# A change to a kernel

A Trainium2 kernel in Tile. Each change is traced through the code before it is run; then its result is given, and at the end why.

## The inputs

From the reference program:

~~~python
D_MODEL = 1024
BATCH = 1
SEQ = 1024
DEPTH = 2
HEAD_DIM = 64
NSA_HEADS = 4
NSA_KV_HEADS = 1
CMP_LEN = 32
CMP_STRIDE = 16
CMP_HIDDEN = 128
SEL_BLOCK = 64
SEL_TOP = 16
NSA_WINDOW = 512
MLA_HEADS = 4
MLA_Q_RANK = 256
MLA_KV_RANK = 128
MLA_NOPE = 64
MLA_ROPE = 32
MLA_V = 64
ROPE_THETA = 10000.0
SWA_HEADS = 8
SWA_KV_HEADS = 1
SWA_WINDOW = 128
REL_BUCKETS = 32
REL_MAX_DIST = 512
N_BIAS_HEADS = NSA_HEADS + SWA_HEADS
Q_BLOCK = 128
NORM_EPS = 1e-6
NEG = -1e30
BIG = 1e9
W_A = NSA_HEADS * HEAD_DIM
W_B = MLA_HEADS * MLA_V
W_C = SWA_HEADS * HEAD_DIM
D_MIX = W_A + W_B + W_C
A_Q = NSA_HEADS * HEAD_DIM
A_KV = 6 * NSA_KV_HEADS * HEAD_DIM
A_GATE = 3 * NSA_HEADS
B_CQ = MLA_Q_RANK
B_CKV = MLA_KV_RANK
B_KR = MLA_ROPE
C_Q = SWA_HEADS * HEAD_DIM
C_KV = 2 * SWA_KV_HEADS * HEAD_DIM
IN_SIZES = (A_Q, A_KV, A_GATE, B_CQ, B_CKV, B_KR, C_Q, C_KV, D_MIX)
D_IN = A_Q + A_KV + A_GATE + B_CQ + B_CKV + B_KR + C_Q + C_KV + D_MIX
_drawn_inputs = setup_inputs
def setup_inputs(seed: int = 0) -> dict:
    key = jax.random.key(seed)
    ks = jax.random.split(key, 14)
    f32 = jnp.float32
    def nrm(k, shape, scale):
        return jax.random.normal(k, shape, f32) * scale
    return {
        'x': nrm(ks[0], (BATCH, SEQ, D_MODEL), 1.0),
        'w_in': nrm(ks[1], (DEPTH, D_MODEL, D_IN), D_MODEL ** -0.5),
        'w_out': nrm(ks[2], (DEPTH, D_MIX, D_MODEL), D_MIX ** -0.5),
        'norm_pre': 1.0 + nrm(ks[3], (DEPTH, D_MODEL), 0.05),
        'norm_post': 1.0 + nrm(ks[4], (DEPTH, D_MODEL), 0.05),
        'cmp_pos': nrm(ks[5], (DEPTH, 2, CMP_LEN, HEAD_DIM), 0.1),
        'cmp_w1': nrm(ks[6], (DEPTH, 2, CMP_LEN * HEAD_DIM, CMP_HIDDEN), (CMP_LEN * HEAD_DIM) ** -0.5),
        'cmp_w2': nrm(ks[7], (DEPTH, 2, CMP_HIDDEN, HEAD_DIM), CMP_HIDDEN ** -0.5),
        'mla_q_norm': 1.0 + nrm(ks[8], (DEPTH, MLA_Q_RANK), 0.05),
        'mla_w_uq': nrm(ks[9], (DEPTH, MLA_Q_RANK, MLA_HEADS * (MLA_NOPE + MLA_ROPE)), MLA_Q_RANK ** -0.5),
        'mla_kv_norm': 1.0 + nrm(ks[10], (DEPTH, MLA_KV_RANK), 0.05),
        'mla_w_ukv': nrm(ks[11], (DEPTH, MLA_KV_RANK, MLA_HEADS * (MLA_NOPE + MLA_V)), MLA_KV_RANK ** -0.5),
        'swa_sinks': nrm(ks[12], (DEPTH, SWA_HEADS), 0.5),
        'rel_bias': nrm(ks[13], (N_BIAS_HEADS, REL_BUCKETS), 0.5),
    }
def setup_inputs(seed=0):
    import zlib
    import numpy as np
    out = dict(_drawn_inputs(seed))
    spreads = {}
    factors = {'mla_q_norm': 3.186, 'swa_sinks': 7.5}
    for name, (base, spread) in spreads.items():
        noise = np.random.default_rng([zlib.crc32(name.encode()), seed]).standard_normal(out[name].shape)
        drawn = base * np.exp(spread * noise) if base else spread * noise
        out[name] = __import__('jax').numpy.asarray(drawn.astype(out[name].dtype))
    for name, factor in factors.items():
        out[name] = (out[name] * factor).astype(out[name].dtype)
    return out
~~~

## The kernel

This version passes the check below. Parts that the changes do not touch are left out, as marked.

~~~python
import math
from contextlib import ExitStack
import numpy as np
import concourse.bass as bass
import concourse.tile as tile
from concourse import mybir
from concourse._compat import with_exitstack
from concourse.masks import make_identity
F16 = mybir.dt.float16
F32 = mybir.dt.float32
AF = mybir.ActivationFunctionType
OP = mybir.AluOpType
T = 1024
D = 1024
DEPTH = 2
NT = T // 128
KT = D // 128
EPS = 1e-6
SW = 256.0
SQ = 16.0
SP = 256.0
SM = 16.0
SEVAC = SQ / SW
ALPHA = 0.125 / (SQ * SQ)
ALPHA_B = 96.0 ** -0.5 / (SQ * SQ)
OSCALE = 1.0 / (SP * SQ)
NC_CMP = T // 16 - 1
MASKED = -1e30 / ALPHA
# ... lines 29 to 36 left out
L_ALL = O_M + 16 * L_M
def t5_bucket(dist):
    dist = np.maximum(dist, 0)
    large = 16 + (np.log(np.maximum(dist, 1).astype(np.float32) / np.float32(16))
                  / np.float32(math.log(512 / 16)) * np.float32(16)).astype(np.int32)
    return np.where(dist < 16, dist, np.minimum(large, 31))
def bucket_rows():
# ... lines 44 to 48 left out
    rows = np.zeros((33, L_ALL), np.float32)
    col = 0
    for d, ok in ((d_a, d_a >= 0), (d_w, d_w < 512), (d_c, (d_c >= 0) & (d_c < 128)), (d_m, d_m >= 0)):
        r = np.where(ok, t5_bucket(d), 32)
        rows[r, col + np.arange(d.size)] = 1.0
        col += d.size
    return rows
def rope_rows():
    half = 16
    inv = np.float32(10000.0) ** (-np.arange(half, dtype=np.float32) / np.float32(half))
    ang = (np.arange(T, dtype=np.float32)[:, None] * inv[None, :]).astype(np.float32)
    c = np.cos(ang.astype(np.float64)).astype(np.float32).T * np.float32(SEVAC)
    s = np.sin(ang.astype(np.float64)).astype(np.float32).T * np.float32(SEVAC)
# ... lines 62 to 67 left out
def row_mask():
    return (np.arange(128) >= 31).astype(np.float32).reshape(128, 1)
@with_exitstack
def trunk(ctx, tc, a, out):
    nc = tc.nc
    pool = ctx.enter_context(tc.tile_pool(name="sb", bufs=1))
    psum = ctx.enter_context(tc.tile_pool(name="ps", bufs=1, space=bass.MemoryType.PSUM))
    uid = [0]
    def sb(shape, dtype, tag, bufs=1):
        uid[0] += 1
        return pool.tile(shape, dtype, tag=tag, name=f"{tag}_{uid[0]}", bufs=bufs)
    def view(base, off, shape, dtype):
        size = math.prod(shape[1:])
        v = base[:shape[0], off:off + (size if dtype == F32 else size // 2)]
        if dtype != F32:
            v = v.bitcast(dtype)
        if len(shape) > 2:
# ... lines 85 to 91 stand in the diff
    def split(src, scale, hi, lo):
        nc.scalar.activation(hi, src, AF.Copy, scale=scale)
# ... lines 94 to 99 stand in the diff
    ones = sb([128, 128], F32, "ones")
    nc.vector.memset(ones, 1.0)
    half_neg = sb([128, 8], F32, "halfneg")
    nc.vector.memset(half_neg, -0.5)
    cstrip = sb([128, 128], F32, "cstrip")
    rmask = sb([128, 1], F32, "rmask")
    zero = sb([128, 1], F32, "zero")
    nc.vector.memset(zero, 0.0)
    rows_d = nc.dram_tensor("bias_rows", (12, L_ALL), F32, kind="Internal").ap()
    rep_a = nc.dram_tensor("bias_rows_a", (4, 128, O_C), F32, kind="Internal").ap()
# ... lines 110 to 115 stand in the diff
    def row_bc(src, l, n):
        return bass.AP(tensor=src.tensor, offset=src.offset + l * n, ap=[[0, 128], [1, n]])
    def rows_ap(h, off, ap):
        return bass.AP(tensor=rows_d.tensor, offset=rows_d.offset + h * L_ALL + off, ap=ap)
    def strip_ap(r, h, off, n):
        pitch = r.shape[2]
# ... lines 122 to 149 stand in the diff
        dma(relT[:32, :], a["relT"])
# ... lines 151 to 159 stand in the diff
                nc.tensor.matmul(p[:12, :m], relT, oh[:, s:s + m], start=True, stop=True)
                nc.vector.tensor_copy(rw[:, s:s + m], p[:12, :m])
            dma(rows_d[:, c0:c0 + n], rw[:, :n])
        for h in range(4):
# ... lines 164 to 175 stand in the diff
                c = (4 * h + k) * 128
                nc.tensor.transpose(p[:, k * 128:(k + 1) * 128], xn[:, c:c + 128], ident)
            split(p.rearrange("p (k t) -> p k t", k=4), 1.0, hT[:, 0, 4 * h:4 * h + 4, t * 128:(t + 1) * 128],
                  hT[:, 1, 4 * h:4 * h + 4, t * 128:(t + 1) * 128])
    def gates_of_layer0(hT):
        r = sb([128, 4128], F32, "R16")
# ... lines 182 to 194 stand in the diff
        w = wh.rearrange("p s (k c) -> p s k c", k=KT)
        for k in range(KT):
            for i, (x, y) in enumerate(HL):
                nc.tensor.matmul(p, w[:, x, k, sub * 128:(sub + 1) * 128], L.hT[:, y, k, c * 512:(c + 1) * 512],
                                 start=(k == 0 and i == 0), stop=(k == KT - 1 and i == 2))
    def by_token(L, wh, width, t, p):
        w = wh.rearrange("p s (k c) -> p s k c", k=KT)
        for k in range(KT):
            for i, (x, y) in enumerate(((0, 0), (1, 0), (0, 1))):
# ... lines 204 to 213 stand in the diff
        t = view(L.sz, 512 * (L.ntmp % 2), [128, 2, 512], F16)
        split(p, scale, t[:, 0], t[:, 1])
        return t
    def stack(L, p, dst, h, c):
        t = parts_of(L, p)
        cs = slice(c * 512, (c + 1) * 512)
        dma(dst[0:64, h, cs], t[:64, 0])
        dma(dst[64:128, h, cs], t[:64, 1])
        dma(dst[64:128, h + 1, cs], t[64:, 0])
        dma(dst[0:64, h + 1, cs], t[64:, 1])
    def rope_table(c):
        t = view(sb([128, D], F32, "x"), 0, [128, 2, 512], F32)
        dma(t, a["rope"][c])
        return t
    def turned(u, us, v, vs, table):
        t = view(sb([128, D], F32, "tmp"), 0, [128, 2, 512], F32)[us]
        nc.vector.tensor_tensor(t[:, 0], u[us], table[us, 0], op=OP.mult)
        nc.vector.tensor_tensor(t[:, 1], v[vs], table[vs, 1], op=OP.mult)
        nc.gpsimd.tensor_tensor(t[:, 0], t[:, 0], t[:, 1], op=OP.add)
        return t[:, 0]
    def latent_tile(L, p, n, xn):
        ss = sb([128, 1], F32, "ss", 3)
        nc.scalar.activation(xn, p, AF.Square, scale=1.0 / SW, accum_out=ss)
        rs = sb([128, 1], F32, "rs", 3)
        rstd_of(rs, ss, 1.0 / n, 1)
        nc.vector.tensor_scalar(xn, p, rs, 1.0 / SW, op0=OP.mult, op1=OP.mult)
    def gained(ps_, g, hi, lo):
        nc.scalar.activation(hi, ps_, AF.Copy, scale=g)
        nc.vector.scalar_tensor_tensor(lo, ps_, g, hi, op0=OP.mult, op1=OP.subtract)
    def compress(L, l, w0):
        xs = [view(L.r, 1040 * s, [128, 2, 16, 65], F16) for s in range(2)]
        pe = sb([128, 2, 16], F32, "pe")
        dma(pe, a["cmp_pos"][l])
        w2 = sb([128, 192], F32, "w2")
        dma(w2, a["cmp_w2"][l])
        for s in range(2):
            split(pe[:, s], SQ, xs[s][:, 0, :, 64], xs[s][:, 1, :, 64])
        for c in range(2):
            p = ps("J")
            project(L, w0, 1, c, p)
            for s in range(2):
                v = p[64 * s:64 * s + 64].rearrange("p (c j o) -> p o j c", j=8, o=2)
                for o in range(2):
# ... lines 257 to 262 stand in the diff
            w1 = split_w(l, 12 + s)
            p = ps("J")
            for j in range(16):
                for i, (x, y) in enumerate(HL):
                    nc.tensor.matmul(p[:, :65], w1[:, x, j * 128:(j + 1) * 128], xs[s][:, y, j, :],
                                     start=(j == 0 and i == 0), stop=(j == 15 and i == 2))
# ... lines 269 to 283 stand in the diff
        L.up = view(r, 2080, [128, 2, 1536], F16)
        L.xn = [view(r, 3616 + 256 * i, [128, 256], F32) for i in range(2)]
        L.V = sb([128, 2, NT, 192], F16, "V")
        L.G = sb([128, NT, 12], F32, "G")
        wv = split_w(l, 10)
        for t in range(NT):
            p = ps("J")
            by_token(L, wv, 204, t, p[:, :204])
            split(p[:, :192], SEVAC, L.V[:, 0, t], L.V[:, 1, t])
            nc.vector.tensor_copy(L.G[:, t], p[:, 192:204])
        w0 = split_w(l, 0)
        L.KA = sb([128, 2, 2, T], F16, "KA")
        for c in range(2):
            cs = slice(c * 512, (c + 1) * 512)
            p = ps("J")
            project(L, w0, 0, c, p)
            t = parts_of(L, p)
            for w in range(2):
                for half in range(2):
                    dma(L.KA[half * 64:half * 64 + 64, w, :, cs], t[w * 64:w * 64 + 64])
        compress(L, l, w0)
        nc.scalar.activation(L.G, L.G, AF.Sigmoid, scale=1.0 / SW)
        for h in range(4):
            nc.vector.tensor_mul(L.G[:, 0, 3 * h:3 * h + 1], L.G[:, 0, 3 * h:3 * h + 1], rmask)
        L.stC = view(sb([128, 2048], F32, "stC"), 0, [128, 8, 256], F32)
        for h in range(8):
            dma(L.stC[:, h], strip_ap(rep_c, h, 0, 256))
        L.nsink = sb([128, 8], F32, "nsink")
        dma(L.nsink, row_bc(a["sinks"], l, 8))
        nc.vector.tensor_scalar(L.nsink, L.nsink, -1.0, None, op0=OP.mult)
        L.gcols = sb([128, 3], F32, "gcols")
        dma(L.gcols, a["lat_norm"][l])
        L.w1 = split_w(l, 1)
        L.KC = sb([128, 2, T], F16, "KC")
        L.KB = sb([96, 4, 2, T], F16, "KB")
        for c in range(2):
            cs = slice(c * 512, (c + 1) * 512)
            table = rope_table(c)
            p = ps("J")
            project(L, L.w1, 0, c, p)
            split(p[:64], SEVAC, L.KC[:64, 0, cs], L.KC[:64, 1, cs])
            v = turned(p, slice(64, 96), p, slice(96, 128), table)
            split(v, 1.0, L.KB[64:96, 0, 0, cs], L.KB[64:96, 0, 1, cs])
# ... lines 327 to 334 stand in the diff
            for c in range(2):
                p = ps("J")
                project(L, w4, s, c, p)
                stack(L, p, L.QC, 2 * s, c)
    def second(L, l):
        up = L.up
        w1 = L.w1.rearrange("p s (k c) -> p s k c", k=KT)[:, :, :, 128:]
        for c in range(2):
            pt = ps("T")
            for t in range(4):
                p = ps("J")
                tok = slice((4 * c + t) * 128, (4 * c + t + 1) * 128)
                for k in range(KT):
                    for i, (x, y) in enumerate(((0, 0), (1, 0), (0, 1))):
                        nc.tensor.matmul(p[:, :128], L.hT[:, y, k, tok], w1[:, x, k],
                                         start=(k == 0 and i == 0), stop=(k == KT - 1 and i == 2))
                xn = L.xn[t % 2][:, :128]
                latent_tile(L, p[:, :128], 128, xn)
                nc.tensor.transpose(pt[:, t * 128:(t + 1) * 128], xn, ident)
                yield 1.4
            cs = slice(c * 512, (c + 1) * 512)
            gained(pt, L.gcols[:, 2:3], L.ckv[:, 0, cs], L.ckv[:, 1, cs])
        w5 = split_w(l, 5)
        for s in range(2):
            for c in range(2):
                p = ps("J")
                project(L, w5, s, c, p)
                stack(L, p, L.QC, 4 + 2 * s, c)
                yield 5.2
        for i in range(2):
            for c in range(2):
                cs = slice(c * 512, (c + 1) * 512)
                p = ps("J")
                for k, (x, y) in enumerate(HL):
                    nc.tensor.matmul(p, up[:, x, 1024 + i * 128:1024 + (i + 1) * 128], L.ckv[:, y, cs],
                                     start=(k == 0), stop=(k == 2))
                t = parts_of(L, p)
                for w in range(2):
                    dma(L.KB[:64, 2 * i + w, :, cs], t[w * 64:w * 64 + 64])
                yield 0.7
        L.VB = sb([128, 2, NT, 256], F16, "VB")
        for t in range(NT):
            p = ps("J")
            for k, (x, y) in enumerate(HL):
                nc.tensor.matmul(p[:, :256], L.ckv[:, y, t * 128:(t + 1) * 128], up[:, x, 1280:1536],
                                 start=(k == 0), stop=(k == 2))
            split(p[:, :256], SEVAC, L.VB[:, 0, t], L.VB[:, 1, t])
            yield 0.4
        w3 = split_w(l, 3)
        L.QB = sb([96, 4, 2, T], F16, "QB")
        nrm = L.nrm
        for c in range(2):
            cs = slice(c * 512, (c + 1) * 512)
            for t in range(4):
                p = ps("J")
                by_token(L, w3, 256, 4 * c + t, p[:, :256])
                latent_tile(L, p[:, :256], 256, L.xn[t % 2])
                pt = ps("T")
                for k in range(2):
                    nc.tensor.transpose(pt[:, k * 128:(k + 1) * 128], L.xn[t % 2][:, k * 128:(k + 1) * 128], ident)
                for k in range(2):
                    gained(pt[:, k * 128:(k + 1) * 128], L.gcols[:, k:k + 1],
                           nrm[:, 0, k, t * 128:(t + 1) * 128], nrm[:, 1, k, t * 128:(t + 1) * 128])
                yield 2.8
            def group(g):
                p = ps("J")
                for k in range(2):
                    for i, (x, y) in enumerate(HL):
                        nc.tensor.matmul(p, up[:, x, k * 512 + g * 128:k * 512 + (g + 1) * 128], nrm[:, y, k],
                                         start=(k == 0 and i == 0), stop=(k == 1 and i == 2))
                return p
            for g in range(2):
                t = parts_of(L, group(g))
                for w in range(2):
                    dma(L.QB[:64, 2 * g + w, :, cs], t[w * 64:w * 64 + 64])
                yield 1.3
            table = rope_table(c)
            t = parts_of(L, turned(group(2), slice(0, 128), group(3), slice(0, 128), table), 1.0)
            for h in range(4):
                dma(L.QB[64:96, h, :, cs], t[32 * h:32 * h + 32])
            yield 2.6
        w2 = split_w(l, 2)
        L.QA = sb([128, 4, T], F16, "QA")
        for s in range(2):
            for c in range(2):
                p = ps("J")
                project(L, w2, s, c, p)
# ... lines 422 to 428 stand in the diff
            for q in range(4):
                zt = view(zs, q % 2 * 512, [128, 2, 256], F32)
                for t in range(2):
                    p = ps("J")
                    by_token(L, w, 256, 2 * q + t, p[:, :256])
                    nc.scalar.activation(zt[:, t], p[:, :256], AF.Copy, scale=1.0 / SW)
                    yield 2.6
                dma(z_d[q * 256:(q + 1) * 256, (g - 6) * 256:(g - 5) * 256].rearrange("(t p) c -> p t c", p=128), zt)
            w = nxt
    def ttr(o, i0, i1, alpha, init, acc):
        nc.vector.tensor_tensor_reduce(o, i0, i1, -alpha, init, OP.add, OP.min, acc)
# ... lines 440 to 447 stand in the diff
        def score(u):
            L, qt, kind, g = u.L, u.qt, u.kind, u.group
            if "mx" not in g:
                g["mx"] = sb([128, 8], F32, "mx", 4)
# ... lines 452 to 459 stand in the diff
                    for i in range(8):
# ... lines 461 to 493 stand in the diff
            if qt > 3:
                runs.append((0 if kind != "win" else qt - 4, qt - 3))
            if kind == "mla":
                alpha, col, mid = ALPHA_B, h, 4 + h
                pairs = [(L.QB[:, h, x, qs], L.KB[:, h, y]) for x, y in HL]
            else:
                w = 0 if kind == "slc" else 1
                alpha, col, mid = ALPHA, 3 * (h % 2) + 1 + w, 6 + h % 2
# ... lines 502 to 507 stand in the diff
                for i, (q, k) in enumerate(pairs):
                    nc.tensor.matmul(p[:, :n], q, k[:, k0 * 128:k1 * 128], start=(i == 0), stop=(i == len(pairs) - 1))
                if kind == "mla":
                    f = n if k1 <= qt else n - 128
                    cut = [(0, f, zero.to_broadcast([128, f]))] * (f > 0)
                    cut += [(f, 128, cstrip)] * (f < n)
                elif k1 > qt:
                    cut = [(0, n, L.stA[:, h, 768 - n:])]
                elif kind == "win":
                    cut = [(0, 128, L.stA[:, h, :128])]
                else:
                    f = n - 128
                    cut = [(0, f, L.stA[:, h, 128:129].to_broadcast([128, f]))] * (f > 0)
                    cut += [(f, 128, L.stA[:, h, 128:256])]
                for o, m, strip in cut:
# ... lines 523 to 530 stand in the diff
                acc = mx[:, col:col + 1] if i == len(todo) - 1 else mx[:, mid:mid + 1]
                ttr(b[:, o:o + m], src, strip, alpha, init, acc)
# ... lines 533 to 556 stand in the diff
                getattr(u, "end_" + u.last)()
        def end_swa(u):
            L, g = u.L, u.group
            h0 = u.h // 4 * 4
            sm, mx = g["sm"][:, :4], g["mx"][:, :4]
            e = sb([128, 4], F32, "es", 2)
            nc.vector.tensor_sub(e, mx, L.nsink[:, h0:h0 + 4])
            nc.scalar.activation(e, e, AF.Exp)
            nc.vector.tensor_add(sm, sm, e)
            rc = sb([128, 6], F32, "rc", 3)
            nc.vector.reciprocal(rc[:, :4], sm)
            nc.vector.tensor_scalar(rc[:, :4], rc[:, :4], OSCALE, None, op0=OP.mult)
            nc.vector.tensor_tensor(u.own(L.QC, h0, 4), g["O"][:, :256].rearrange("p (k d) -> p k d", d=64),
                                    rc[:, :4].unsqueeze(2).to_broadcast([128, 4, 64]), op=OP.mult)
        def own(u, q, h, n):
            return q[:, h:h + n, u.qt * 128:(u.qt + 1) * 128].bitcast(F32)
        def end_win(u):
            L, g = u.L, u.group
            h0 = u.h // 2 * 2
            rc = sb([128, 6], F32, "rc", 3)
            nc.vector.reciprocal(rc, g["sm"])
            nc.vector.scalar_tensor_tensor(rc, rc, OSCALE, L.G[:, u.qt, 3 * h0:3 * h0 + 6], op0=OP.mult, op1=OP.mult)
            t = sb([128, D], F32, "tmp")[:, :384]
            tv = t.rearrange("p (h b d) -> p h b d", h=2, b=3)
            nc.vector.tensor_tensor(t.rearrange("p (k d) -> p k d", d=64),
                                    g["O"][:, :384].rearrange("p (k d) -> p k d", d=64),
                                    rc.unsqueeze(2).to_broadcast([128, 6, 64]), op=OP.mult)
            nc.gpsimd.tensor_tensor(tv[:, :, 0], tv[:, :, 0], tv[:, :, 1], op=OP.add)
            nc.gpsimd.tensor_tensor(u.own(L.QA, h0, 2), tv[:, :, 0], tv[:, :, 2], op=OP.add)
        def end_mla(u):
            L, g, qt = u.L, u.group, u.qt
            sz = g["sz"]
            rc = sb([128, 6], F32, "rc", 3)
            nc.vector.reciprocal(rc[:, :4], g["sm"][:, :4])
            nc.vector.tensor_scalar(rc[:, :4], rc[:, :4], OSCALE, None, op0=OP.mult)
            for h in range(4):
# ... lines 593 to 604 stand in the diff
            if 0 <= i - 1 < n:
                units[i - 1].turn()
            while more and spent < total * done / whole:
# ... lines 608 to 647 stand in the diff
            dma(gpre, row_bc(a["norm_pre"], l + 1, D))
            hT = sb([128, 2, KT, T], F16, "HT")
        wo = []
        for i in range(2):
            wh = view(sb([128, 2048], F32, "W", 2), 0, [128, 2, 2, D], F16)
            wo.append(wh)
        r = sb([128, 4128], F32, "R16")
        for i in range(2):
            wo.append(view(r, 2048 * i, [128, 2, 2, D], F16))
# ... lines 657 to 677 stand in the diff
                for k in range(KT):
# ... lines 679 to 709 stand in the diff
                                            sz[:, :256].rearrange("p (k d) -> p k d", d=64), u.own(L.QA, 0, 4), op=OP.mult)
                    nc.gpsimd.tensor_tensor(sz[:, 512:].rearrange("p (k d) -> p k d", d=64),
                                            sz[:, 512:].rearrange("p (k d) -> p k d", d=64), u.own(L.QC, 0, 8), op=OP.mult)
                u.score()
            if 0 <= i - 1 < n:
# ... lines 715 to 722 stand in the diff
                        for _ in gen:
                            pass
                    gen = output(u.qt, u.group)
        for _ in gen or ():
            pass
        return hT
    dma(cstrip, a["causal"])
    dma(rmask, a["row_mask"])
    hT = sb([128, 2, KT, T], F16, "HT")
    gates_of_layer0(hT)
    bias_setup()
    for l in range(DEPTH):
        L = Layer()
        L.hT = hT
        first(L, l)
        run(swa_units(L), second(L, l), 75.0)
        third(L, l)
        run(nsa_units(L), gate_path(L, l), 83.0)
        hT = last_phase(L, l, a["x"] if l == 0 else x1_d, x1_d if l < DEPTH - 1 else out)
def lay_out(inp):
    f = {k: np.asarray(v) for k, v in inp.items()}
    w = f["w_in"]
    o = np.cumsum([0, 256, 384, 12, 256, 128, 32, 512, 128, 1024])
# ... lines 746 to 752 left out
    def by_partition(m):
        n = m.shape[-1]
        return np.ascontiguousarray(m.reshape(DEPTH, KT, 128, n).transpose(0, 2, 1, 3).reshape(DEPTH, 128, KT * n))
    d = {"x": f["x"].reshape(T, D)}
    d["w_in"] = np.stack([by_partition(w[:, :, c]) for c in cols], axis=1)
    d["w_v"] = by_partition(w[:, :, np.concatenate([kv[3], kv[5], ckv[64:], ag])])
    d["w_out"] = by_partition(f["w_out"])
# ... lines 760 to 764 left out
    d["w_up"] = np.concatenate([uq, ukv[..., :64].reshape(DEPTH, 128, 256),
# ... lines 766 to 768 left out
    d["cmp_w1"] = f["cmp_w1"].reshape(DEPTH, 2, 16, 128, 128).transpose(0, 1, 3, 2, 4).reshape(DEPTH, 2, 128, 2048)
    w2 = f["cmp_w2"]
    d["cmp_w2"] = np.concatenate([w2[:, 0], w2[:, 0], w2[:, 1]], axis=-1)
# ... lines 772 to 775 left out
    d["relT"] = f["rel_bias"].T
# ... lines 777 to 781 left out
_INS = ['x', 'w_in', 'w_out', 'norm_pre', 'norm_post', 'cmp_pos', 'cmp_w1', 'cmp_w2', 'mla_q_norm', 'mla_w_uq',
        'mla_kv_norm', 'mla_w_ukv', 'swa_sinks', 'rel_bias']
_OUTS = [((1, 1024, 1024), 'float32')]
def kernel(**inputs):
# ... lines 786 to 789 left out
    for name, v in lay_out({k: inputs[k] for k in _INS}).items():
        arrays[f"in_{name}_dram"] = v
        aps[name] = nc.dram_tensor(f"in_{name}_dram", v.shape, mybir.dt.from_np(v.dtype), kind="ExternalInput").ap()
    out = nc.dram_tensor("out_0_dram", _OUTS[0][0], F32, kind="ExternalOutput").ap()
# ... lines 794 to 797 left out
~~~

## The check

Each version is built for the chip and then run in the instruction-level simulator with its race detector on. The run must end, and the outputs must be finite and agree with the reference within bounds. A version can fail by a data race, a semaphore race, a deadlock, NaN or inf, wrong values, a read of memory that it has not written, or a refusal by the build. The simulator fills memory that was never written with NaN and refuses most reads of bytes that still belong to an earlier tile. Tile gives a tile its slot at its first write; tiles of one tag take their slots in the order in which the code first writes them, while other ready work may be reordered; a deadlock over slots is found when the kernel is built.

## Change 1, to the kernel above

~~~diff
--- before.py
+++ after.py
@@ -85,7 +85,7 @@
             names = "abcd"[:len(shape) - 1]
             v = v.rearrange(f"p ({' '.join(names)}) -> p {' '.join(names)}", **dict(zip(names, shape[1:])))
         return v
-    BUFS = {"S": 3, "T": 2, "O": 1, "J": 2}
+    BUFS = {"S": 3, "T": 1, "O": 2, "J": 2}
     def ps(tag):
         uid[0] += 1
         return psum.tile([128, 512], F32, tag=tag, name=f"ps{tag}_{uid[0]}", bufs=BUFS[tag])
@@ -94,6 +94,17 @@
         nc.vector.scalar_tensor_tensor(lo, src, scale, hi, op0=OP.mult, op1=OP.subtract)
     def dma(o, i):
         nc.sync.dma_start(o, i)
+    class Ring:
+        def __init__(self, base, off, size):
+            self.base, self.off, self.size, self.at = base, off, size, 0
+        def take(self, shape, dtype):
+            n = math.prod(shape[1:])
+            n = n if dtype == F32 else n // 2
+            if self.at + n > self.size:
+                self.at = 0
+            self.at += n
+            return view(self.base, self.off + self.at - n, shape, dtype)
+    arena = sb([128, 5120], F32, "arena")
     HL = ((0, 0), (0, 1), (1, 0))
     ident = sb([128, 128], F32, "ident")
     make_identity(nc, ident)
@@ -110,6 +121,8 @@
     rep_c = nc.dram_tensor("bias_rows_c", (8, 128, L_C), F32, kind="Internal").ap()
     z_d = nc.dram_tensor("gate_rows", (T, D), F32, kind="Internal").ap()
     x1_d = nc.dram_tensor("x_mid", (T, D), F32, kind="Internal").ap()
+    def turn_by_dma(o, i):
+        nc.sync.dma_start_transpose(o, i)
     def rstd_of(dst, ss, scale, n):
         nc.vector.tensor_scalar(dst, ss, scale, EPS, op0=OP.mult, op1=OP.add)
         nc.gpsimd.tensor_tensor(dst, dst, half_neg[:, :n], op=OP.pow)
@@ -122,28 +135,34 @@
         return bass.AP(tensor=r.tensor, offset=r.offset + h * 128 * pitch + off + 127, ap=[[pitch - 1, 128], [1, n]])
     plan = []
     for l in range(DEPTH):
-        plan += [(l, g) for g in (10, 0, 12, 13, 1, 11, 4, 5, 3, 2, 6, 7, 8, 9, 20, 21, 22, 23)]
+        plan += [(l, g, h) for g in (10, 0, 12, 13, 1, 11, 4, 5, 3, 2, 6, 7, 8, 9, 20, 21, 22, 23) for h in range(2)]
     loaded = {}
     pending = list(plan)
+    SIZE = {10: 8 * 204, 11: 1536}
     def load_next():
         if not pending:
             return
-        l, g = pending.pop(0)
-        ws = sb([128, 2048], F32, "ringS", 2)
+        l, g, h = pending.pop(0)
+        n = SIZE.get(g, 2048) // 2
+        ws = sb([128, T], F32, "ringS", 3)
         if g < 10:
-            dma(ws, a["w_in"][l, g])
+            src = a["w_in"][l, g]
         elif g == 10:
-            dma(ws[:, :8 * 204], a["w_v"][l])
+            src = a["w_v"][l]
         elif g == 11:
-            dma(ws[:, :1536], a["w_up"][l])
+            src = a["w_up"][l]
         elif g < 20:
-            dma(ws, a["cmp_w1"][l, g - 12])
+            src = a["cmp_w1"][l, g - 12]
         else:
-            dma(ws, a["w_out"][l, :, (g - 20) * 2048:(g - 19) * 2048])
-        loaded[l, g] = ws
-    def take(l, g):
-        ws = loaded.pop((l, g))
-        return ws
+            src = a["w_out"][l, :, (g - 20) * 2048:(g - 19) * 2048]
+        dma(ws[:, :n], src[:, h * n:(h + 1) * n])
+        loaded[l, g, h] = ws
+    def split_into(l, g, hi, lo):
+        n = SIZE.get(g, 2048) // 2
+        for h in range(2):
+            ws = loaded.pop((l, g, h))
+            split(ws[:, :n], SW, hi[:, h * n:(h + 1) * n], lo[:, h * n:(h + 1) * n])
+            load_next()
     def bias_setup():
         relT = sb([33, 12], F32, "relT")
         nc.vector.memset(relT[32:33, :], MASKED)
@@ -151,9 +170,9 @@
         nc.vector.tensor_scalar(relT[:32, :], relT[:32, :], 1.0 / ALPHA, None, op0=OP.mult)
         for c0 in range(0, L_ALL, 1024):
             n = min(1024, L_ALL - c0)
-            oh = sb([33, T], F32, "P", 3)
+            oh = arena[:33, c0 % 2048:c0 % 2048 + T]
             dma(oh[:, :n], a["buckets"][:, c0:c0 + n])
-            rw = sb([12, T], F32, "Pt", 2)
+            rw = arena[:12, 2048 + c0 % 2048:2048 + c0 % 2048 + T]
             for s in range(0, n, 512):
                 m = min(512, n - s)
                 p = ps("T")
@@ -164,12 +183,17 @@
             dma(rep_a[h], rows_ap(h, 0, [[0, 128], [1, O_C]]))
         for h in range(8):
             dma(rep_c[h], rows_ap(4 + h, O_C, [[0, 128], [1, L_C]]))
-    def normed(hT, xt, xn, gpre, t, junk):
+    def normed(hT, xt, xn, gpre, t, hl=None):
         ss = sb([128, 1], F32, "ss", 3)
-        nc.scalar.activation(junk, xt, AF.Square, accum_out=ss)
+        nc.scalar.activation(xn, xt, AF.Square, accum_out=ss)
         rs = sb([128, 1], F32, "rs", 3)
         rstd_of(rs, ss, 1.0 / D, 1)
         nc.vector.scalar_tensor_tensor(xn, xt, rs, gpre, op0=OP.mult, op1=OP.mult)
+        if hl is not None:
+            split(xn, 1.0, hl[:, 0], hl[:, 1])
+            for i in range(2):
+                turn_by_dma(hT[:, i, :, t * 128:(t + 1) * 128], hl[:, i])
+            return
         for h in range(2):
             p = ps("T")
             for k in range(4):
@@ -182,13 +206,12 @@
         m = sb([128, 2048], F32, "stC")
         gpre = view(m, 0, [128, D], F32)
         dma(gpre, row_bc(a["norm_pre"], 0, D))
-        junk = view(m, 1024, [128, D], F16)
         for t in range(NT):
             xt = view(r, 1024 * (t % 4), [128, D], F32)
             dma(xt, a["x"][t * 128:(t + 1) * 128, :])
-            if t in (1, 3):
+            if t in (1, 2, 3):
                 load_next()
-            normed(hT, xt, sb([128, D], F32, ("x", "tmp")[t % 2]), gpre, t, junk)
+            normed(hT, xt, sb([128, D], F32, ("x", "tmp")[t % 2]), gpre, t)
     class Layer:
         pass
     def project(L, wh, sub, c, p):
@@ -204,10 +227,9 @@
                 nc.tensor.matmul(p, L.hT[:, y, k, t * 128:(t + 1) * 128], w[:, x, k, :width],
                                  start=(k == 0 and i == 0), stop=(k == KT - 1 and i == 2))
     def split_w(l, g):
-        n = 8 * 204 if g == 10 else 2048
+        n = SIZE.get(g, 2048)
         wh = view(sb([128, 2048], F32, "W", 2), 0, [128, 2, n], F16)
-        split(take(l, g)[:, :n], SW, wh[:, 0], wh[:, 1])
-        load_next()
+        split_into(l, g, wh[:, 0], wh[:, 1])
         return wh
     def parts_of(L, p, scale=SEVAC):
         L.ntmp += 1
@@ -257,6 +279,7 @@
                     dst = xs[s][64 * o:64 * o + 64, :, :8, 32 * c:32 * c + 32]
                     split(v[:, o], SEVAC, dst[:, 0], dst[:, 1])
         hid = sb([128, 2, 64], F32, "hid")
+        nc.vector.memset(hid, 0.0)
         hb = sb([128, 2], F32, "hb")
         for s in range(2):
             nc.vector.tensor_copy(xs[s][:, :, 8:, 0:64], xs[s][:, :, :8, 1:65])
@@ -269,15 +292,16 @@
             nc.vector.tensor_scalar(hb[:, s:s + 1], p[:, 64:65], 1.0 / (SW * SQ), None, op0=OP.mult)
             nc.scalar.activation(hid[:, s, :NC_CMP], p[:, :NC_CMP], AF.Silu, bias=hb[:, s:s + 1], scale=1.0 / (SW * SQ))
         L.KM = sb([128, 2, 64], F16, "KM")
-        L.VM = sb([64, 2, 64], F16, "VM")
+        L.VM = sb([128, 2, 64], F16, "VM")
         p = ps("T")
-        nc.tensor.matmul(p[:, :NC_CMP], w2[:, :128], hid[:, 0, :NC_CMP], start=True, stop=True)
-        split(p[:, :NC_CMP], SQ, L.KM[:, 0, :NC_CMP], L.KM[:, 1, :NC_CMP])
-        nc.tensor.matmul(p[:NC_CMP, 128:192], hid[:, 1, :NC_CMP], w2[:, 128:], start=True, stop=True)
-        split(p[:NC_CMP, 128:192], SQ, L.VM[:NC_CMP, 0], L.VM[:NC_CMP, 1])
+        nc.tensor.matmul(p[:, :64], w2[:, :128], hid[:, 0], start=True, stop=True)
+        split(p[:, :64], SQ, L.KM[:, 0], L.KM[:, 1])
+        for half in range(2):
+            nc.tensor.matmul(p[64 * half:64 * half + 64, 128:192], hid[:, 1], w2[:, 128:], start=True, stop=True)
+        split(p[:, 128:192], SQ, L.VM[:, 0], L.VM[:, 1])
     def first(L, l):
         L.ntmp = 0
-        L.sz = sb([128, D], F32, "sz")
+        L.sz = sb([128, D], F32, "sz", 2)
         r = L.r = sb([128, 4128], F32, "R16")
         L.ckv = view(r, 0, [128, 2, T], F16)
         L.nrm = view(r, 1024, [128, 2, 2, 512], F16)
@@ -327,8 +351,7 @@
         dma(L.KC[64:], L.KC[:64])
         for h in range(1, 4):
             dma(L.KB[64:96, h], L.KB[64:96, 0])
-        split(take(l, 11)[:, :1536], SW, L.up[:, 0], L.up[:, 1])
-        load_next()
+        split_into(l, 11, L.up[:, 0], L.up[:, 1])
         w4 = split_w(l, 4)
         L.QC = sb([128, 8, T], F16, "QC")
         for s in range(2):
@@ -422,7 +445,7 @@
                 stack(L, p, L.QA, 2 * s, c)
                 yield 5.2
     def gate_path(L, l):
-        zs = sb([128, D], F32, "sz")
+        zs = sb([128, D], F32, "sz", 2)
         w = split_w(l, 6)
         for g in range(6, 10):
             nxt = split_w(l, g + 1) if g < 9 else None
@@ -440,8 +463,10 @@
     def expo(b, mx, sm):
         nc.scalar.activation(b, b, AF.Exp, bias=mx, scale=-1.0, accum_out=sm)
     BIGF = 3.0e38
+    ALL = slice(0, 128)
     class Unit:
-        def __init__(self, L, kind, qt, h, group, last):
+        def __init__(self, L, kind, qt, h, group, last, rings):
+            self.rings = rings
             self.L, self.kind, self.qt, self.h, self.group, self.last = L, kind, qt, h, group, last
             nk = 128 * (qt + 1)
             self.weight = {"slc": nk, "win": min(nk, 640), "cmp": 200, "swa": min(2 * nk, 512), "mla": nk}[kind] + 200
@@ -452,8 +477,7 @@
                 g["sm"] = sb([128, 6], F32, "sm", 4)
             mx, sm = g["mx"], g["sm"]
             qs = slice(qt * 128, (qt + 1) * 128)
-            b = u.b = sb([128, T], F32, "P", 3)
-            u.blocks, u.pv = [], []
+            u.pv = []
             if kind == "cmp":
                 if "cm" not in g["tile"]:
                     cm = g["tile"]["cm"] = view(L.r, 3072 + 256 * (qt % 2), [128, 4, 64], F32)
@@ -461,33 +485,33 @@
                         dma(cm[i * 16:(i + 1) * 16, :, :NC_CMP],
                             rows_ap(0, O_M + 63 - 8 * qt - i, [[L_M, 16], [L_ALL, 4], [1, NC_CMP]]))
                 cm = g["tile"]["cm"]
+                b = u.b = u.rings[0].take([128, 128], F32)
                 p = ps("S")
                 for j in range(2):
                     h = u.h + j
-                    r = slice(j * 64, j * 64 + NC_CMP)
+                    r = slice(j * 64, j * 64 + 64)
                     for s in range(2):
-                        nc.tensor.matmul(p[:, r], L.QA[:, h, qs], L.KM[:, s, :NC_CMP], start=(s == 0), stop=(s == 1))
-                    ttr(b[:, r], p[:, r], cm[:, h, :NC_CMP], ALPHA, BIGF, mx[:, 3 * j:3 * j + 1])
+                        nc.tensor.matmul(p[:, r], L.QA[:, h, qs], L.KM[:, s], start=(s == 0), stop=(s == 1))
+                    ttr(b[:, r], p[:, r], cm[:, h], ALPHA, BIGF, mx[:, 3 * j:3 * j + 1])
                     expo(b[:, r], mx[:, 3 * j:3 * j + 1], sm[:, 3 * j:3 * j + 1])
-                    u.blocks.append((j * 64, NC_CMP))
-                    u.pv.append((j, 3 * j, L.VM[:NC_CMP]))
+                    u.pv.append((0, r, 3 * j, L.VM[r]))
                 return
             if kind == "swa":
                 k0 = max(0, qt - 1)
                 nk = 128 * (qt + 1 - k0)
                 p = ps("S")
+                b = u.b = u.rings[0].take([128, 2 * nk], F32)
                 for j in range(2):
                     h = u.h + j
                     col = h % 4
-                    r = slice(j * 256, j * 256 + nk)
+                    r = slice(j * nk, j * nk + nk)
                     for s in range(2):
                         nc.tensor.matmul(p[:, r], L.QC[:, h, qs], L.KC[:, s, k0 * 128:k0 * 128 + nk],
                                          start=(s == 0), stop=(s == 1))
                     ttr(b[:, r], p[:, r], L.stC[:, h, 256 - nk:], ALPHA, L.nsink[:, h:h + 1], mx[:, col:col + 1])
                     expo(b[:, r], mx[:, col:col + 1], sm[:, col:col + 1])
                     for i in range(nk // 128):
-                        u.pv.append((len(u.blocks), col, L.V[:, :, k0 + i, 128:192]))
-                        u.blocks.append((j * 256 + i * 128, 128))
+                        u.pv.append((len(u.pv), ALL, col, L.V[:, :, k0 + i, 128:192]))
                 return
             h = u.h
             runs = [(max(0, qt - 3), qt + 1)]
@@ -502,6 +526,7 @@
                 pairs = [(L.QA[:, h, qs], L.KA[:, w, s]) for s in range(2)]
             todo = []
             c = 0
+            b = u.b = u.rings[0].take([128, sum(128 * (k1 - k0) for k0, k1 in runs)], F32)
             for k0, k1 in runs:
                 n = 128 * (k1 - k0)
                 p = ps("S")
@@ -523,8 +548,7 @@
                     todo.append((c + o, m, p[:, o:o + m], strip))
                 for k in range(k0, k1):
                     v = L.VB[:, :, k, h * 64:(h + 1) * 64] if kind == "mla" else L.V[:, :, k, w * 64:(w + 1) * 64]
-                    u.pv.append((len(u.blocks), col, v))
-                    u.blocks.append((c + (k - k0) * 128, 128))
+                    u.pv.append((len(u.pv), ALL, col, v))
                 c += n
             init = BIGF
             for i, (o, m, src, strip) in enumerate(todo):
@@ -533,24 +557,20 @@
                 init = acc
             expo(b[:, :c], mx[:, col:col + 1], sm[:, col:col + 1])
         def turn(u):
-            u.pt = sb([128, 2, 8, 128], F16, "Pt", 2)
-            for g in range(0, len(u.blocks), 4):
-                bl = u.blocks[g:g + 4]
-                n, w = len(bl), bl[0][1]
-                p = ps("T")
-                for i, (o, _) in enumerate(bl):
-                    nc.tensor.transpose(p[:w, i * 128:(i + 1) * 128], u.b[:, o:o + w], ident)
-                split(p[:w, :n * 128].rearrange("p (k t) -> p k t", k=n), SP, u.pt[:w, 0, g:g + n], u.pt[:w, 1, g:g + n])
+            n = u.b.shape[1]
+            hl = u.rings[1].take([128, 2, n], F16)
+            split(u.b, SP, hl[:, 0], hl[:, 1])
+            u.pt = u.rings[2].take([128, 2, n // 128, 128], F16)
+            turn_by_dma(u.pt.rearrange("p s k q -> p (s k) q"), hl.rearrange("p s k -> p (s k)"))
         def values(u):
             g = u.group
             if "O" not in g:
                 g["O"] = ps("O")
-            last = {key: n for n, (_, key, _) in enumerate(u.pv)}
+            last = {key: n for n, (_, _, key, _) in enumerate(u.pv)}
             seen = set()
-            for n, (i, key, v) in enumerate(u.pv):
-                w = u.blocks[i][1]
+            for n, (i, rows, key, v) in enumerate(u.pv):
                 for j, (x, y) in enumerate(HL):
-                    nc.tensor.matmul(g["O"][:, key * 64:(key + 1) * 64], u.pt[:w, x, i, :], v[:, y],
+                    nc.tensor.matmul(g["O"][:, key * 64:(key + 1) * 64], u.pt[rows, x, i, :], v[:, y],
                                      start=(key not in seen and j == 0), stop=(last[key] == n and j == 2))
                 seen.add(key)
             if u.last:
@@ -593,12 +613,13 @@
                 s = sz[:, 256 + h * 64:256 + (h + 1) * 64]
                 nc.vector.scalar_tensor_tensor(s, g["O"][:, h * 64:(h + 1) * 64], rc[:, h:h + 1], s,
                                                op0=OP.mult, op1=OP.mult)
+    LAG = 3
     def run(units, filler, total):
         whole = sum(u.weight for u in units) or 1
         done = spent = 0.0
         more = True
         n = len(units)
-        for i in range(n + 2):
+        for i in range(n + LAG):
             if i < n:
                 units[i].score()
                 done += units[i].weight
@@ -608,40 +629,44 @@
                 w = next(filler, None)
                 more = w is not None
                 spent += w or 0
-            if 0 <= i - 2 < n:
-                units[i - 2].values()
+            if 0 <= i - LAG < n:
+                units[i - LAG].values()
         for _ in filler:
             pass
     def swa_units(L):
         r = []
+        rings = (Ring(arena, 0, 1536), Ring(arena, 1536, 1536), Ring(arena, 3072, 2048))
         for hg in (0, 4):
             for qt in range(NT):
                 g = {}
-                r.append(Unit(L, "swa", qt, hg, g, None))
-                r.append(Unit(L, "swa", qt, hg + 2, g, "swa"))
+                r.append(Unit(L, "swa", qt, hg, g, None, rings))
+                r.append(Unit(L, "swa", qt, hg + 2, g, "swa", rings))
         return r
     def nsa_units(L):
         r = []
+        rings = (Ring(arena, 0, 2560), Ring(sb([128, 2048], F32, "stC"), 0, 2048), Ring(arena, 2560, 2560))
         for qt in range(NT):
             tile = {}
             for h in (0, 2):
                 g = {"tile": tile}
-                r.append(Unit(L, "cmp", qt, h, g, None))
+                r.append(Unit(L, "cmp", qt, h, g, None, rings))
                 for j in range(2):
-                    r.append(Unit(L, "slc", qt, h + j, g, None))
-                    r.append(Unit(L, "win", qt, h + j, g, "win" if j else None))
+                    r.append(Unit(L, "slc", qt, h + j, g, None, rings))
+                    r.append(Unit(L, "win", qt, h + j, g, "win" if j else None, rings))
         return r
     def third(L, l):
         L.r = sb([128, 4128], F32, "R16")
         L.stA = view(L.r, 0, [128, 4, 768], F32)
+        for i in range(2):
+            nc.vector.memset(view(L.r, 3072 + 256 * i, [128, 4, 64], F32)[:, :, 63:], MASKED)
         for h in range(4):
             dma(L.stA[:, h, :128], strip_ap(rep_a, h, O_W, 128))
             dma(L.stA[:, h, 128:], strip_ap(rep_a, h, O_A + 384, 640))
     def last_phase(L, l, x_src, x_dst):
         m = sb([128, 2048], F32, "stC")
         spare = sb([128, 2048], F32, "KA")
-        mt = view(m, 1024, [128, 2, KT, 128], F16)
-        junk = view(m, 1024, [128, 2 * D], F16)[:, :D]
+        mts = [view(m, 1024, [128, 2, KT, 128], F16), sb([128, 2, KT, 128], F16, "V")]
+        rings = (Ring(arena, 0, 2560), Ring(spare, 0, 2048), Ring(arena, 2560, 2560))
         hT = None
         if l + 1 < DEPTH:
             gpre = view(m, 0, [128, D], F32)
@@ -657,21 +682,19 @@
         gpost = sb([128, D], F32, "KC")
         dma(gpost, row_bc(a["norm_post"], l, D))
         for i in range(4):
-            split(take(l, 20 + i), SW, wo[i][:, 0].rearrange("p k c -> p (k c)"), wo[i][:, 1].rearrange("p k c -> p (k c)"))
-            load_next()
+            split_into(l, 20 + i, wo[i][:, 0].rearrange("p k c -> p (k c)"), wo[i][:, 1].rearrange("p k c -> p (k c)"))
         def output(qt, g):
-            sz = g["sz"]
-            for h in range(2):
-                p = ps("T")
-                for k in range(4):
-                    c = (4 * h + k) * 128
-                    nc.tensor.transpose(p[:, k * 128:(k + 1) * 128], sz[:, c:c + 128], ident)
-                split(p.rearrange("p (k t) -> p k t", k=4), SM, mt[:, 0, 4 * h:4 * h + 4], mt[:, 1, 4 * h:4 * h + 4])
-            if qt % 2:
-                xt, y = spare[:, :D], spare[:, D:]
-            else:
-                xt, y = sb([128, D], F32, "x"), sb([128, D], F32, "tmp")
+            hl = rings[1].take([128, 2, D], F16)
+            split(g["sz"], SM, hl[:, 0], hl[:, 1])
+            mt = mts[qt % 2]
+            turn_by_dma(mt.rearrange("p s k q -> p (s k) q"), hl.rearrange("p s k -> p (s k)"))
+            xt = sb([128, D], F32, "x")
             dma(xt, x_src[qt * 128:(qt + 1) * 128, :])
+            yield 0.0
+            y = sb([128, D], F32, "tmp")
+            ss = sb([128, 2], F32, "ssy", 3)
+            rs = sb([128, 1], F32, "rs", 3)
+            halves = []
             for h in range(2):
                 p = ps("J")
                 cs = slice(h * 512, (h + 1) * 512)
@@ -679,31 +702,32 @@
                     for i, (x, w) in enumerate(HL):
                         nc.tensor.matmul(p, mt[:, x, k], wo[k // 2][:, w, k % 2, cs],
                                          start=(k == 0 and i == 0), stop=(k == KT - 1 and i == 2))
-                nc.scalar.activation(y[:, cs], p, AF.Copy, scale=1.0 / (SM * SW))
+                nc.scalar.activation(y[:, cs], p, AF.Square, scale=D ** -0.5, accum_out=ss[:, h:h + 1])
+                halves.append((p, cs))
                 yield 5.2
-            ss = sb([128, 1], F32, "ss", 3)
-            rs = sb([128, 1], F32, "rs", 3)
-            nc.scalar.activation(junk, y, AF.Square, accum_out=ss)
-            rstd_of(rs, ss, 1.0 / D, 1)
-            nc.vector.scalar_tensor_tensor(y, y, rs, gpost, op0=OP.mult, op1=OP.mult)
+            sc = (SM * SW) ** 2
+            nc.vector.tensor_scalar(rs, ss[:, 0:1], ss[:, 1:2], EPS * sc, op0=OP.add, op1=OP.add)
+            nc.gpsimd.tensor_tensor(rs, rs, half_neg[:, :1], op=OP.pow)
+            for p, cs in halves:
+                nc.vector.scalar_tensor_tensor(y[:, cs], p, rs, gpost[:, cs], op0=OP.mult, op1=OP.mult)
             nc.vector.tensor_tensor(xt, xt, y, op=OP.add)
             dma(x_dst[qt * 128:(qt + 1) * 128, :], xt)
             if hT is not None:
-                normed(hT, xt, y, gpre, qt, junk)
+                normed(hT, xt, y, gpre, qt, rings[1].take([128, 2, D], F16))
             yield 1.0
         gen = None
         units = []
         for qt in range(NT):
             g = {}
             for h in range(4):
-                units.append(Unit(L, "mla", qt, h, g, "mla" if h == 3 else None))
+                units.append(Unit(L, "mla", qt, h, g, "mla" if h == 3 else None, rings))
         n = len(units)
-        for i in range(n + 2):
+        for i in range(n + LAG):
             if i < n:
                 u = units[i]
                 if u.h == 0:
                     qt = u.qt
-                    sz = u.group["sz"] = sb([128, D], F32, "sz")
+                    sz = u.group["sz"] = sb([128, D], F32, "sz", 2)
                     dma(sz, z_d[qt * 128:(qt + 1) * 128, :])
                     nc.scalar.activation(sz, sz, AF.Silu)
                     nc.gpsimd.tensor_tensor(sz[:, :256].rearrange("p (k d) -> p k d", d=64),
@@ -715,8 +739,8 @@
                 units[i - 1].turn()
             if gen is not None and next(gen, None) is None:
                 gen = None
-            if 0 <= i - 2 < n:
-                u = units[i - 2]
+            if 0 <= i - LAG < n:
+                u = units[i - LAG]
                 u.values()
                 if u.last:
                     if gen is not None:
~~~

### Trace

1. The diff in order.
- `BUFS`: T goes 2→1 and O 1→2, for 3+1+2+2 = 8 banks.
- `Ring` and `arena` [128, 5120] F32 are new; `turn_by_dma` is new.
- Weights load as halves, three `ringS` slots of 4 KiB.
- `bias_setup` puts `oh` and `rw` in `arena`; `normed` gets a DMA-transpose path.
- `compress`: `hid` zeroed, `KM` widened to 64 columns, `VM` on 128 partitions in two halves.
- `sz` gets 2 slots.
- `Unit`: `b`, `hl`, `pt` come from three rings; `turn` transposes by DMA.
- `run` and `last_phase`: lag 2 becomes `LAG = 3`.
- `third` memsets column 63 of the `cm` views.
- `output`: statistics read from PSUM, `mts` in two buffers, `ssy` new.

2. Space, in bytes per partition. Removed: `P` 3·4096 and `Pt` 2·4096 = 20480. Added: `arena` 20480. `ringS` goes 16384→12288 and `sz` 4096→8192. Net zero, plus `ssy` (three small slots). The large tags sum as HT 32768, R16 16512, KB, QC, QB, W 16384 each, ringS 12288, KA, stC, VB, QA, sz 8192 each, V 6144, KC, x, tmp 4096 each, arena 20480: 206976. The constants and small tiles bring it to about 211800, against about 208 KiB. It fits.

3. Weight halves. Does the order agree with the takes? `plan` lists each g with h 0, 1; `gates_of_layer0` calls `load_next()` at t = 1, 2, 3, so (10,0), (10,1), (0,0) fill three slots. `split_into` pops (10,0), splits it, then loads (0,1) into the slot just read. Each later take pops in `plan` order, so no slot waits on a later take.

4. Column 63 of the compressed keys. Who writes it? `nc.vector.memset(hid, 0.0)` precedes the Silu writes to `:NC_CMP`, so column 63 of `hid` is 0, and so are `KM` column 63 and `VM` rows 63 and 127. `third` writes `MASKED` to `cm` column 63, and the later DMAs write only `:NC_CMP`. The exponential there is 0, except in wholly masked rows, whose gate `rmask` makes 0. No unwritten byte is read.

5. The new PSUM arithmetic in `output`. Each half's Square has scale `D ** -0.5`, so `ss` sums to mean(p²). With p = SM·SW·y, EPS is multiplied by `(SM * SW) ** 2`; p·rs is then the normalized y. `tensor_scalar` takes one pointer scalar and one immediate, both legal. GpSimd's pow touches only SBUF. Two J tiles stay live across the yields, and J has two banks; `gen` finishes before the next begins its matmuls.

6. DMA transposes. They are issued from `nc.sync` only, 2-byte, into SBUF, with 128 partitions. The Trainium skill warns of two transposing streams at once; here there is a single stream. `hl` is [128, 2n] and `pt` is [128, 2n/128, 128], so block s·(n/128)+k holds keys of block k, part s, as `values` expects.

7. `values` for `cmp`: `u.pt[rows, x, i, :]` with rows 0:64, then 64:128, both into `g["O"]`. The two sets of matmuls are different row tiles of the array writing one bank and the same quadrants. The Trainium skill's PSUM page says different row tiles may not access one bank at the same time, and that software must keep them apart; Tile gives two TensorE instructions only queue order. The old code used `u.pt[:w, ...]`, always from row 0. This is a hazard on the chip at every `cmp` unit; whether the simulator's detector models concurrent row tiles cannot be read from the code.

8. Ring lifetimes. How many `pt` regions must survive? In iteration i the order is `units[i].score()`, `units[i - 1].turn()`, `units[i - LAG].values()`. Unit u takes `pt` at iteration u+1 and is read at u+3, after `turn` of u+1 and u+2. Three are therefore live. `b` is taken at u and read at u+1 after `score` of u+1, so two are live. `hl` is consumed at once.

9. SWA: n = 2·nk, at most 512 words. The ring of 2048 holds three of 512, and the positions run 256, 512, 1024, 1536, 2048, then wrap to [0,512), whose owner was read long before. The second head group starts at 1536: [1536,1792), [1792,2048), [0,512). No overlap. For `b`, 1536 words hold two of 512 likewise. SWA closes.

10. MLA: `rings = (Ring(arena, 0, 2560), ..., Ring(arena, 2560, 2560))`. A unit takes n = 128·(qt+1) words, since 2n F16 elements are n words. By hand, `at` after each unit: qt 0: 128 to 512; qt 1: 768 to 1536; qt 2: 1920, 2304, 384, 768; qt 3: 1280, 1792, 2304, 512; qt 4: 1152, 1792, 2432, 640; qt 5: 1408, 2176, 768, 1536; qt 6: 2432, 896, 1792, 896; qt 7: 1920, 1024, 2048, 1024.

Unit 20 (qt 5, h 0) holds [640,1408) and unit 22 takes [0,768). `turn(22)` runs in iteration 23 before `values(20)` in the same iteration, so words 640 to 767 of unit 20's `pt` are already unit 22's.

At qt 7, unit 28 holds [896,1920), unit 29 takes [0,1024), unit 30 [1024,2048). Before `values(28)` almost all of unit 28's weights have been replaced. Three times 1024 is 3072, above 2560, so no placement could save it.

11. Does `b` also fail? Score ring positions are the same. Unit 28's `b` is [896,1920), and `score(29)` writes [0,1024) before `turn(28)` splits it. The first 128 columns then hold head 1's exponentials. A second overlap, independent of the first.

12. NSA, layer 0, qt 7: the sequence is cmp 128, slc 1024, win 640, slc 1024, win 640. The live `pt` trio slc, win, slc is 2688 words against 2560, so an overlap is forced there too, already in the first layer.

13. What does the overlap look like to the machine? All regions are slices of one tile, so Tile tracks the accesses in program order: the transpose DMA of unit u+2 is written first, and the matmuls of unit u wait for it and read it. No race and no stale-slot refusal arises, since `arena` is never released. The bytes are finite F16 weights of another head, divided by unit u's own `sm`. Heads 0 to 3 are independent, so rows 640 to 1023 of the MLA part get mixed weights, and rows 896 to 1023 mostly the wrong head's.

14. Other slots. `sz` of qt−1 is split by `output` at iteration 4·qt+3, before the third tile's first write at 4·qt+4; `mx` and `sm` have 4 slots for at most three live groups. `stC` is free after the SWA run. No cycle appears.

15. Weighing. The ring overrun happens on every schedule and gives finite but wrong attention in both layers. The row-tile sharing of the O bank in step 7 comes earlier in the program but depends on the detector's modelling and on timing. The forecast is a run that ends with outputs outside the bounds; a reported PSUM conflict is the second possibility.

Verdict before the run: it gives wrong values (chance of passing: 4 in 100).

### Result

The version failed with a data race.

~~~text
PsumBankConflict: PSUM bank conflict (core 0): PE WRITE(psO_355_3115) and the earlier PE WRITE(psO_355_3115) both use PSUM bank 6, partitions 0-31, and nothing orders them: the earlier instruction is PE instruction #3625 and engine PE is only synchronized with PE instructions through #3591. PSUM collision: two Tensor Engine matmuls from different row tiles (stationary operands at SBUF partitions 0 and 64, tiling mode 64x128) write the same PSUM bank quadrant (partitions 0-127 and 0-127) without ordering. The PE array runs different row tiles of one tiling mode concurrently; on trn2 this is NRT error 1004 (PSUM_COLLISION) at 4 or more fp32 columns per matmul and silently wrong sums at 1-2 columns.
Prior Instruction I-3118 :  PE Matmult out=[dt.float32@psO_355_3115_set:[[512, 128], [1, 64]]] in=[dt.float16@VM_99_820_set:[[128, 64], [1, 64]], dt.float16@arena_1_61_set+5248:[[10240, 64], [1, 128]]] start_tensor_calc=False stop_tensor_calc=True tile_size=(64, 128) tile_position=(0, 0) ldweights=False 
Current Instruction I-3119 :  PE Matmult out=[dt.float32@psO_355_3115_set+192:[[512, 128], [1, 64]]] in=[dt.float16@VM_99_820_set+8192:[[128, 64], [1, 64]], dt.float16@arena_1_61_set+660480:[[10240, 64], [1, 128]]] start_tensor_calc=True stop_tensor_calc=False tile_size=(64, 128) tile_position=(64, 0) ldweights=False 
~~~

## Trying a fix

Step 7 found it: I-3118 and I-3119 read `VM` and `arena` at rows 0 and 64 and write `psO_355_3115`, bank 6. Zero-padding each head's `VM` to 128 rows leaves one row tile. Steps 10 to 12 hold too; fixed slots must end that overrun.

~~~diff
--- before.py
+++ after.py
@@ -99,6 +99,5 @@
             self.base, self.off, self.size, self.at = base, off, size, 0
         def take(self, shape, dtype):
-            n = math.prod(shape[1:])
-            n = n if dtype == F32 else n // 2
+            n = math.gcd(self.size, 1024)
             if self.at + n > self.size:
                 self.at = 0
@@ -293,11 +292,13 @@
             nc.scalar.activation(hid[:, s, :NC_CMP], p[:, :NC_CMP], AF.Silu, bias=hb[:, s:s + 1], scale=1.0 / (SW * SQ))
         L.KM = sb([128, 2, 64], F16, "KM")
-        L.VM = sb([128, 2, 64], F16, "VM")
+        L.VM = sb([128, 2, 2, 64], F16, "VM")
+        nc.vector.memset(L.VM, 0.0)
         p = ps("T")
         nc.tensor.matmul(p[:, :64], w2[:, :128], hid[:, 0], start=True, stop=True)
         split(p[:, :64], SQ, L.KM[:, 0], L.KM[:, 1])
         for half in range(2):
-            nc.tensor.matmul(p[64 * half:64 * half + 64, 128:192], hid[:, 1], w2[:, 128:], start=True, stop=True)
-        split(p[:, 128:192], SQ, L.VM[:, 0], L.VM[:, 1])
+            r = slice(64 * half, 64 * half + 64)
+            nc.tensor.matmul(p[r, 128:192], hid[:, 1], w2[:, 128:], start=True, stop=True)
+            split(p[r, 128:192], SQ, L.VM[r, 0, half], L.VM[r, 1, half])
     def first(L, l):
         L.ntmp = 0
@@ -495,5 +496,5 @@
                     ttr(b[:, r], p[:, r], cm[:, h], ALPHA, BIGF, mx[:, 3 * j:3 * j + 1])
                     expo(b[:, r], mx[:, 3 * j:3 * j + 1], sm[:, 3 * j:3 * j + 1])
-                    u.pv.append((0, r, 3 * j, L.VM[r]))
+                    u.pv.append((0, ALL, 3 * j, L.VM[:, :, j]))
                 return
             if kind == "swa":
@@ -636,5 +637,5 @@
     def swa_units(L):
         r = []
-        rings = (Ring(arena, 0, 1536), Ring(arena, 1536, 1536), Ring(arena, 3072, 2048))
+        rings = (Ring(arena, 0, 1536), Ring(arena, 1536, 1536), Ring(arena, 3072, 1536))
         for hg in (0, 4):
             for qt in range(NT):
@@ -645,5 +646,5 @@
     def nsa_units(L):
         r = []
-        rings = (Ring(arena, 0, 2560), Ring(sb([128, 2048], F32, "stC"), 0, 2048), Ring(arena, 2560, 2560))
+        rings = (Ring(arena, 0, 2048), Ring(sb([128, 2048], F32, "stC"), 0, 2048), Ring(arena, 2048, 3072))
         for qt in range(NT):
             tile = {}
@@ -667,5 +668,5 @@
         spare = sb([128, 2048], F32, "KA")
         mts = [view(m, 1024, [128, 2, KT, 128], F16), sb([128, 2, KT, 128], F16, "V")]
-        rings = (Ring(arena, 0, 2560), Ring(spare, 0, 2048), Ring(arena, 2560, 2560))
+        rings = (Ring(arena, 0, 2048), Ring(spare, 0, 2048), Ring(arena, 2048, 3072))
         hT = None
         if l + 1 < DEPTH:
~~~

Every compressed value matmul now contracts over all 128 rows, and zeros cancel the other head. `take` steps by 512 words in rings of 1536 and by 1024 in rings of 2048 and 3072, so three transposed regions and two score regions survive, filling `arena`'s 5120 words in NSA and MLA. `VM` grows by 256 bytes, to about 212056 against about 208 KiB. A later fault that the stopped run never reached is the remaining risk; a pass is likely. Chance of passing: 80 in 100.

The patched version passed the check.

The run confirms that the patched version passes; it was not run on a chip. The patch cures the row-tile fault without added ordering and keeps `LAG = 3`. Each compressed value product now covers 128 rows, half of them zeros, and a 128-word `cmp` region takes a whole 1024-word slot. The slot hunks were not tested alone. "Steps 10 to 12 hold too" passes over "almost all": units 29 and 30 replace all of unit 28's `pt`. `take` should also check that a shape fits its slot.

## Why change 1 failed

The Trainium skill's PSUM page has the rule: matmuls of different row tiles of one tiling mode may not write one bank and quadrant at the same time, and software must order them. Queue order is not enough. Before the change `u.pt[:w, x, i, :]` started at partition 0 for both heads, so there was one row tile.

The fault is also real on a chip: error 1004 at four or more fp32 columns, and these matmuls have 64.

The trace in hindsight. Step 7 found the exact pair, then left it open: whether the detector "models concurrent row tiles cannot be read from the code". Step 15 therefore put it behind the ring overrun, as dependent on the detector and "on timing". That was the error. The check tests for ordering, nothing in `values` orders the matmuls of the two `cmp` heads, and the hazard recurs in every `cmp` unit. It also comes first: SWA closes in step 9, and a `cmp` unit opens the first NSA group, ahead of the large qt where step 12 forces an overlap.

A recount bears out the overlaps of steps 10 to 12. That they end in wrong values is likely, but no run showed it. Step 13 misplaces the damage: at qt 7 (rows 896 to 1023) only heads 0 and 1 lose their `pt`, while heads 2 and 3 keep theirs, and at qt 6 (rows 768 to 895) the `pt` of heads 1 to 3 is wholly replaced, not mixed. The patched version does not have them: with slots of 1024 words, two regions of `b` and three of `pt` are exactly what the order of `score`, `turn` and `values` keeps live.

To carry over. When a change makes matmuls use different row tiles of one tiling mode, such as partitions 0–63 and 64–127, check whether they write one PSUM bank and quadrant. If nothing but queue order separates them, treat it as a certain fault even where their columns are disjoint.
